# A change to a kernel

A Trainium2 kernel in Tile. Each change is traced through the code before it is run; then its result is given, and at the end why.

## The inputs

From the reference program:

~~~python
D_MODEL = 1024
BATCH = 1
SEQ = 2048
DEPTH = 1
CHUNK = 64
N_META = 16
D_MIX = D_MODEL
HEAD_DIM = 64
LRU_WIDTH = D_MIX // 4
LRU_HEADS = LRU_WIDTH // HEAD_DIM
CONV_A = 4
LRU_C = 8.0
FOX_WIDTH = D_MIX // 2
FOX_HEADS = FOX_WIDTH // HEAD_DIM
Q_BLOCK = 128
RWKV_WIDTH = D_MIX - LRU_WIDTH - FOX_WIDTH
RWKV_HEADS = RWKV_WIDTH // HEAD_DIM
W_RANK = 64
A_RANK = 64
G_RANK = 128
V_RANK = 32
GN_EPS = 64e-5
A_COLS = 2 * LRU_WIDTH
B_COLS = 3 * FOX_WIDTH + FOX_HEADS
C_COLS = 3 * RWKV_WIDTH + W_RANK + A_RANK + G_RANK
D_IN = A_COLS + B_COLS + C_COLS
C_SPLITS = (RWKV_WIDTH, 2 * RWKV_WIDTH, 3 * RWKV_WIDTH, 3 * RWKV_WIDTH + W_RANK, 3 * RWKV_WIDTH + W_RANK + A_RANK)
D_FF = 2816
CONV_F = 3
EPS = 1e-6
kernel_name = "hybrid_lru_fox_rwkv7_stream_block"
~~~

The reference program's inputs, by name, type and shape:

~~~text
x: float32 [1, 2048, 1024]
meta_tokens: float32 [16, 1024]
norm_mix_pre: float32 [1, 1024]
norm_mix_post: float32 [1, 1024]
norm_ffn_pre: float32 [1, 1024]
norm_ffn_post: float32 [1, 1024]
w_in: float32 [1, 1024, 3080]
w_out: float32 [1, 1024, 1024]
lru_conv_w: float32 [1, 4, 256]
lru_conv_b: float32 [1, 256]
lru_gate_a_w: float32 [1, 4, 64, 64]
lru_gate_a_b: float32 [1, 256]
lru_gate_x_w: float32 [1, 4, 64, 64]
lru_gate_x_b: float32 [1, 256]
lru_lambda: float32 [1, 256]
fox_f_bias: float32 [1, 8]
rwkv_mu: float32 [1, 1024]
rwkv_w0: float32 [1, 256]
rwkv_w_up: float32 [1, 64, 256]
rwkv_a0: float32 [1, 256]
rwkv_a_up: float32 [1, 64, 256]
rwkv_g_up: float32 [1, 128, 256]
rwkv_v0: float32 [0, 256]
rwkv_v_down: float32 [0, 256, 32]
rwkv_v_up: float32 [0, 32, 256]
rwkv_k_k: float32 [1, 256]
rwkv_k_a: float32 [1, 256]
rwkv_r_k: float32 [1, 4, 64]
rwkv_ln_w: float32 [1, 256]
rwkv_ln_b: float32 [1, 256]
ffn_up: float32 [1, 1024, 5632]
ffn_conv: float32 [1, 3, 5632]
ffn_down: float32 [1, 2816, 1024]
~~~

## The kernel

This version passes the check below. Parts that the changes do not touch are left out, as marked.

~~~python
from contextlib import ExitStack, nullcontext
import concourse.bass as bass
import concourse.tile as tile
from concourse import mybir
from concourse.masks import make_identity
from concourse._compat import with_exitstack
F32 = mybir.dt.float32
F32R = mybir.dt.float32r
BF16 = mybir.dt.bfloat16
I32 = mybir.dt.int32
AF = mybir.ActivationFunctionType
ALU = mybir.AluOpType
# ... lines 13 to 15 left out
P = 128
D = 1024
KD = D // P
META = 16
SEQ = 2048
# ... lines 21 to 26 left out
NFF = FF // P
class Core:
    def __init__(self, tc, ctx):
# ... lines 30 to 34 left out
        self.const = ctx.enter_context(tc.tile_pool(name="const", bufs=1))
# ... lines 36 to 40 left out
    def n(self, s):
        self.uid += 1
        return f"{s}_{self.uid}"
    def evac(self, out, src):
        self.flip ^= 1
        if self.flip:
            self.acted = self.nc.scalar.activation(out, src, AF.Copy)
        else:
            self.nc.vector.tensor_copy(out, src)
# ... lines 50 to 55 left out
def rsqrt(nc, y, x, t, each=None):
    stt = nc.vector.scalar_tensor_tensor
    nc.vector.tensor_scalar(y.bitcast(I32), x.bitcast(I32), -0.5, RSQRT_SEED, op0=ALU.mult, op1=ALU.add)
    for i in range(3):
        stt(t, y, -0.5, y, op0=ALU.mult, op1=ALU.mult)
        nc.vector.tensor_tensor(t, t, x, op=ALU.mult)
        if each is not None and i == 2:
# ... lines 63 to 66 left out
def rstd_from(nc, v, ss, width, apart=False):
# ... lines 68 to 72 left out
    for _ in range(3):
# ... lines 74 to 80 left out
def rstd_root(core, v, sums, width):
    nc = core.nc
    ms, y = v[:, 0:1], v[:, 2:3]
    nc.vector.tensor_scalar(ms, sums[1], 1.0 / width, EPS, op0=ALU.mult, op1=ALU.add)
    nc.scalar.activation(y, sums[0], AF.Sqrt, scale=1.0 / width, bias=ms)
    nc.vector.reciprocal(y, y)
    return y
def rstd_of(core, v, src, width, junk):
    ss = v[:, 4:5]
    if core.root:
        half = width // 2
        sums = ss, v[:, 5:6]
        for i, acc in enumerate(sums):
            cs = slice(half * i, half * i + half)
            core.nc.scalar.activation(junk[:, cs], src[:, cs], AF.Square, accum_out=acc)
        return rstd_root(core, v, sums, width)
    core.nc.scalar.activation(junk, src, AF.Square, accum_out=ss)
    return rstd_from(core.nc, v, ss, width, core.apart)
def norm_transpose(core, pools, psum, src, rows, gain, pieces, after=nullcontext):
    nc = core.nc
    xt = pools["nt"].tile([P, D], F32, tag="nt_x", name=core.n("xt"))
    nc.sync.dma_start(xt[:rows], src)
    junk = pools["st"].tile([P, D], BF16, tag="stv", name=core.n("xj"))
    v = pools["nt"].tile([P, 6], F32, tag="rs", name=core.n("rs"))
    with after():
        rs = rstd_of(core, v[:rows], xt[:rows], D, junk[:rows])
    nc.vector.scalar_tensor_tensor(xt[:rows], xt[:rows], rs, gain[:rows], op0=ALU.mult, op1=ALU.mult)
    transpose_split(core, psum, xt, rows, pieces)
def transpose_split(core, psum, xt, rows, pieces):
    nc = core.nc
    for k0 in range(0, KD, 4):
        ps = psum.tile([P, 4, P], F32, tag="mm", name=core.n("pst"))
# ... lines 113 to 117 left out
        for hi, lo, c, r0, n in pieces:
            ds_, ss_ = slice(c, c + n), slice(r0, r0 + n)
            nc.scalar.activation(hi[:, ks, ds_], ps[:, :, ss_], AF.Copy)
            nc.vector.tensor_tensor(lo[:, ks, ds_], ps[:, :, ss_], hi[:, ks, ds_], op=ALU.subtract)
def split_load(core, pool, raws, src, shape, tag):
    hi = pool.tile(shape, F32R, tag=tag + "h", name=core.n(tag + "h"))
    lo = pool.tile(shape, F32R, tag=tag + "l", name=core.n(tag + "l"))
    load_parts(core, raws, src, hi[:], lo[:])
    return hi, lo
def load_parts(core, raws, src, hi, lo, behind=()):
    pool, tag, bufs = raws
    raw = pool.tile(list(hi.shape), F32, tag=tag, name=core.n("raw"), bufs=bufs)
    core.loaded = core.nc.sync.dma_start(raw[:], src)
    with ExitStack() as order:
        for ins in behind:
            order.enter_context(core.tc.issue_after(ins.ins))
        core.rounded = core.nc.scalar.activation(hi, raw[:], AF.Copy)
    core.nc.vector.tensor_tensor(lo, raw[:], hi, op=ALU.subtract)
def mm3(nc, out, ah, al, bh, bl, first, last, more=False):
    nc.tensor.matmul(out, ah, bh, start=first, stop=False, skip_group_check=more)
    nc.tensor.matmul(out, ah, bl, start=False, stop=False, skip_group_check=more)
    nc.tensor.matmul(out, al, bh, start=False, stop=last, skip_group_check=more)
def w_in_tokens(part):
    tiles = [(0, META)] + [(META + P * i, P) for i in range(SEQ // P)]
    cuts = ((0, 4, 7), (7, 10, 13), (13, 15, 17))[part]
    return [tiles[a:e] for a, e in zip(cuts, cuts[1:])]
def w_in_norm(core, pools, psum, x, meta, gain, part):
    blocks = []
    for b, tl in enumerate(w_in_tokens(part)):
        t0 = tl[0][0]
        n = sum(r for _, r in tl)
# ... lines 149 to 166 stand in the diff
        pl, tags = (pools["nt"], ("nt_x", "nt_x")) if core.turns % 4 > 1 else (pools["w"], ("wh", "wl"))
        pair = [pl.tile([P, KD, P], F32R, tag=tag, name=core.n(s)) for s, tag in zip(("wh", "wl"), tags)]
    for t, kept in zip(pair, w_in_kept(scr, c0)):
        t = t[:].rearrange("p k c -> p (k c)").bitcast(F32)
        core.loaded = core.nc.sync.dma_start(*((kept, t) if part == 0 else (t, kept)))
    return pair
def w_in_step(core, pools, psum, weights, block, kind, c0, scr):
    nc = core.nc
    wh, wl = weights
    st = pools["st"]
    t0, n, tl, hi, lo = block
    ps = psum.tile([P, 512], F32, tag="mm", name=core.n("psp"))
    for k in range(KD):
        mm3(nc, ps[:, :n], wh[:, k], wl[:, k], hi[:, k], lo[:, k], k == 0, k == KD - 1)
    if kind in ("q", "k"):
        sc = 0.125 if kind == "q" else 1.0
        r0 = c0 - (512 if kind == "q" else 1024)
        oh = st.tile([P, 400], F32R, tag="sth", name=core.n("sth"))
        ol = st.tile([P, 400], F32R, tag="stl", name=core.n("stl"))
        core.acted = nc.scalar.activation(oh[:, :n], ps[:, :n], AF.Copy, scale=sc)
        nc.vector.scalar_tensor_tensor(ol[:, :n], ps[:, :n], sc, oh[:, :n], op0=ALU.mult, op1=ALU.subtract)
        nc.sync.dma_start(scr[kind + "h"][r0 : r0 + P, t0 : t0 + n], oh[:, :n].bitcast(F32))
        nc.sync.dma_start(scr[kind + "l"][r0 : r0 + P, t0 : t0 + n], ol[:, :n].bitcast(F32))
# ... lines 190 to 192 left out
    if kind != "v":
        r0 = c0 if kind == "a" else c0 - 2056 + A_ROWS
        nc.sync.dma_start(scr["p"][r0 : r0 + P, PAD + t0 : PAD + t0 + n], o[:, :n])
        return
    def turn():
        r0 = c0 - 1536
        pt = psum.tile([P, 4, P], F32, tag="mm", name=core.n("psv"))
        for i, (s, rows) in enumerate(tl):
            nc.tensor.transpose(pt[:rows, i], o[:, s - t0 : s - t0 + rows], core.ident[:])
        ot = st.tile([P, 4, P], F32, tag="stv", name=core.n("stv"))
        i0 = 0
        if tl[0][1] < P:
            s, rows = tl[0]
            core.evac(ot[:rows, 0], pt[:rows, 0])
            nc.sync.dma_start(scr["v"][s : s + rows, r0 : r0 + P], ot[:rows, 0])
            i0 = 1
        m = len(tl)
        core.evac(ot[:, i0:m], pt[:, i0:m])
        s = tl[i0][0]
        nc.sync.dma_start(
            scr["v"][s : s + P * (m - i0), r0 : r0 + P].rearrange("(j p) c -> p j c", p=P), ot[:, i0:m]
        )
    return turn
def w_in_gate(core, pools, psum, w_in, blocks, scr, part):
    nc = core.nc
    c0 = 2048
    w = pools["w"].tile([P, KD, P], F32R, tag="wh", name=core.n("fw"))
    flat, kept = w[:].rearrange("p k c -> p (k c)").bitcast(F32), w_in_kept(scr, 3 * D)[0]
    if part == 0:
        raw = pools["st"].tile([P, KD, 8], F32, tag="stv", name=core.n("fraw"))
        nc.sync.dma_start(raw[:], w_in[:, c0 : c0 + 8].rearrange("(k p) c -> p k c", p=P))
        nc.vector.memset(w[:].bitcast(F32), 0.0)
        nc.scalar.activation(w[:, :, 0:8], raw[:], AF.Copy)
        nc.vector.tensor_tensor(w[:, :, 32:40], raw[:], w[:, :, 0:8], op=ALU.subtract)
# ... lines 227 to 233 stand in the diff
            nc.tensor.matmul(ps[:, :n], w[:, k], lo[:, k], start=False, stop=k == KD - 1)
        a = pools["st"].tile([8, 400], F32, tag="sth", name=core.n("fa"))
        nc.scalar.activation(a[:, :n], ps[32:40, :n], AF.Copy)
# ... lines 237 to 246 stand in the diff
    def step(*args):
        after = w_in_step(core, pools, psum, *args, scr)
# ... lines 249 to 254 stand in the diff
            step(w, block, kind, c0)
            yield block is blocks[-1]
    last = [(w_in_weights(core, pools, w_in, c0, scr, part), kind, c0) for kind, c0 in units[-2:]]
    for block in blocks:
        for w, kind, c0 in last:
            step(w, block, kind, c0)
            yield kind == "q" and c0 == last[-1][2]
def scratch(tc, ctx, core):
    dr = ctx.enter_context(tc.tile_pool(name="scr", bufs=1, space=DRAM))
    scr = {
        "p": dr.tile([A_ROWS + C_ROWS, PAD + T], F32, name="scr_p"),
        "v": dr.tile([T, 512], F32, name="scr_v"),
        "f": dr.tile([8, T], F32, name="scr_f"),
        "ch": dr.tile([8, T], F32, name="scr_ch"),
        "cl": dr.tile([8, T], F32, name="scr_cl"),
        "den": dr.tile([8, T], F32, name="scr_den"),
# ... lines 271 to 274 left out
        "part": dr.tile([SEQ, D], F32, name="scr_part"),
        "us": dr.tile([NFF, P, 4 * 512], F32, name="scr_us"),
        "wo": dr.tile([KD, 2, P, D], F32, name="scr_wo"),
# ... lines 278 to 281 left out
        scr[s] = dr.tile([512, T], F32, name="scr_" + s)
# ... lines 283 to 291 left out
    core.future = c.tile([META, META], F32, name="future")
    core.futureb, core.identb = (c.tile([P, P], BF16, name=s) for s in ("futureb", "identb"))
# ... lines 294 to 299 left out
    core.ones_row = c.tile([1, P], F32, name="ones_row")
    nc.vector.memset(core.ones_row[:], 1.0)
    core.ccol = c.tile([P, NKT, NH], F32, name="ccol")
    nc.vector.memset(core.ccol[:], 0.0)
    core.cref = c.tile([P, NKT, NH], F32, name="cref")
    core.ncref = c.tile([1, NKT, NH], F32, name="ncref")
    core.ctail = c.tile([NH, META], F32, name="ctail")
    nc.vector.memset(core.ctail[:], 0.0)
    core.ones_col = c.tile([P, 1], F32R, name="ones_col")
    nc.vector.memset(core.ones_col[:].bitcast(F32), 1.0)
    core.ones_64 = c.tile([META, 64], F32, name="ones_64")
    nc.vector.memset(core.ones_64[:], 1.0)
    core.ones_8 = c.tile([NH, 1], F32, name="ones_8")
    nc.vector.memset(core.ones_8[:], 1.0)
def gate_block(core, R, f_bias, scr, tl):
    nc = core.nc
    t0, n = tl[0][0], sum(r for _, r in tl)
    if t0 == 0:
        core.fb = core.const.tile([NH, 1], F32, name="fb")
# ... lines 319 to 328 left out
    nc.vector.tensor_tensor(x, x, a, op=ALU.subtract)
# ... lines 330 to 339 left out
    nc.scalar.activation(ch, c, AF.Copy, scale=-1.0)
    nc.vector.scalar_tensor_tensor(cl, c, -1.0, ch, op0=ALU.mult, op1=ALU.subtract)
# ... lines 342 to 360 left out
    nc.scalar.activation(core.ncref[:, js].rearrange("p j h -> p (j h)"), ps[0:1, :w], AF.Copy, scale=-1.0)
class Attn:
    ONES = 1
    def __init__(self, core, pool, psum, more, scr):
        self.core, self.pool, self.psum, self.more, self.scr = core, pool, psum, more, scr
# ... lines 366 to 373 left out
        for i in range(self.AHEAD + 1):
            q3 = pool.tile([P, 512], F32R, tag=f"q3_{i}", name=core.n("q3"), bufs=1)
            self.fixed(q3, None, self.ONES)
            self.ring["q3"].append(q3)
            q2 = pool.tile([P, 512], F32R, tag=f"q2_{i}", name=core.n("q2"), bufs=1)
            nc.vector.memset(q2[64:128].bitcast(F32), 0.0)
            self.ring["q2"].append(q2)
# ... lines 381 to 385 left out
            self.ring["k"].append((k1, v1))
    def rear(self, pool, tag):
        k2 = pool.tile([P, 2, KHALF], F32R, tag=tag, name=self.core.n("k2"), bufs=1)
        self.fixed(None, k2, self.ONES)
        self.ring["k2"].append(k2)
    def fixed(self, q, k, ones):
        if q is not None:
# ... lines 393 to 395 left out
        if k is not None:
# ... lines 397 to 409 left out
    def ps(self, tag, bufs):
        return self.psum.tile([P, 512], F32, tag=tag, name=self.core.n(tag), bufs=bufs)
# ... lines 412 to 416 left out
    def keys(self, h, nt):
        nc, scr = self.nc, self.scr
# ... lines 419 to 439 left out
        self.loads.append(values)
        return k1, k2, v1
    def maxima(self, h, b, keys):
        nc, core, scr = self.nc, self.core, self.scr
        k1, k2, v1 = keys
        r = slice(64 * h, 64 * h + 64)
        t0, n, ref = META + 512 * b, 512, 4 * b
# ... lines 447 to 458 left out
        for i, (qo, rows, prior) in enumerate(qt):
# ... lines 460 to 491 left out
    def meta(self, pool):
        nc, core, scr = self.nc, self.core, self.scr
# ... lines 494 to 501 left out
        for t, r0, src in ((k2, 0, "kh"), (q3, 0, "qh"), (k1, 0, "kh"), (k1, 64, "kl"), (q1, 0, "qh"), (q1, 64, "qh"), (q2, 0, "ql")):
            nc.sync.dma_start(t[r0 : r0 + 64].bitcast(F32), heads(src))
        for i, s in enumerate(("ch", "cl")):
# ... lines 505 to 520 left out
        nc.vector.scalar_tensor_tensor(sh[:, 0], sh[:, 0], -1.0, ref, op0=ALU.mult, op1=ALU.subtract)
        tt(sh[:, 1], ref, col, op=ALU.subtract)
# ... lines 523 to 553 left out
    def weights(self, h, b, keys, queries, fill):
        nc, core, scr = self.nc, self.core, self.scr
        k1, k2, v1 = keys
        q1, q2, bias = queries
        t0, n = META + 512 * b, 512
# ... lines 559 to 565 left out
        sums, done = {}, 0
# ... lines 567 to 590 left out
        def group_values(group, ps_, start, end):
            if start:
                sums["po"] = self.psum.tile([P, 512], F32, tag="pv", name=core.n("po"), bufs=1)
# ... lines 594 to 720 left out
        for i, step in enumerate(ready):
# ... lines 722 to 725 left out
        for _ in self.beside:
# ... lines 727 to 729 left out
def columns(core, pool, psum, vecs, name, out=None):
# ... lines 731 to 734 left out
    at = 0
    rows = pool.tile([P, P], F32, tag="colrows", name=core.n("rows"))
# ... lines 737 to 757 left out
CH = 64
# ... lines 759 to 828 left out
class Rwkv:
# ... lines 830 to 835 left out
        self.core, self.pool, self.dpool, self.psum, self.epsum = core, pool, dpool, psum, epsum
        self.scr, self.k = scr, k
# ... lines 838 to 841 left out
    def ps(self):
        return self.psum.tile([P, 512], F32, tag="at", name=self.core.n("rps"), bufs=2)
    def pe(self):
        return self.epsum.tile([P, 512], F32, tag="ae", name=self.core.n("eps"), bufs=1)
    def raw(self, row, c0, c1):
        raw = self.t([P, 2, 260], "raw", bufs=2)[:, :, : c1 - c0]
        self.nc.sync.dma_start(raw, self.scr["p"][row : row + 2 * P, c0:c1].rearrange("(p r) t -> r p t", p=2))
        return raw
    def mixed(self, row, col, c0, n, outs):
        nc, k = self.nc, self.k
        raw = self.raw(C0R + row, c0 - 1, c0 + n)
# ... lines 853 to 857 left out
    def block(self, b):
# ... lines 859 to 861 left out
        c0 = PAD + self.start(b)
        nc, k, core = self.nc, self.k, self.core
# ... lines 864 to 880 left out
        for rows, s, out in ((slice(0, 64), "w0_h", sig), (slice(64, 128), "a0_h", av)):
# ... lines 882 to 891 left out
        rows = min(P, n)
# ... lines 893 to 946 left out
    def chunks(self, b, nch, sg, rav, bk, wc, bon):
        nc, k, core = self.nc, self.k, self.core
# ... lines 949 to 954 left out
        for c0 in range(0, m2, 4):
# ... lines 956 to 1102 left out
        gt, rp = self.t([P, m2, CH], "gt"), rav[:, :, 0]
# ... lines 1104 to 1119 left out
        gain = self.ps().rearrange("p (c a t) -> p c a t", a=2, t=64)
# ... lines 1121 to 1144 left out
        on = og[:R_, 0:4].rearrange("p j t -> p (j t)")[:, : 256 * ntl].rearrange("p (q a t) -> p q a t", a=2, t=P)
        fo = og[:, 8:12].rearrange("p j t -> p (j t)")[:, : 2 * CH * nch].rearrange("p (a t) -> p a t", a=2)
        sm = self.t([P, 4, ntl * 2, 2], "gsm")
        mean, ss, r1, t0 = (sm[:R_, i] for i in range(4))
# ... lines 1149 to 1198 left out
        t0 = self.start(b) + a
# ... lines 1200 to 1243 left out
def lru_block(core, R, scr, k, b):
    nc = core.nc
    t0 = max(0, Rwkv.start(b))
    n = min(T, Rwkv.start(b + 1)) - t0
    c0 = PAD + t0
    tt = nc.vector.tensor_tensor
    stt = nc.vector.scalar_tensor_tensor
    def tl(s):
        return R.t([P, 256], s, bufs=2 if s == "lu" else 1)[:, :n]
    def raw(row, a):
# ... lines 1254 to 1295 left out
        self.core, self.pools, self.wide, self.turn = core, pools, False, -1
# ... lines 1297 to 1304 left out
def w_out_split(core, pool, w_out, scr):
    for k in range(KD):
        raw = pool.tile([P, D], F32, tag="nt_x", name=core.n("raw"))
# ... lines 1308 to 1310 left out
        hi, lo = (pool.tile([P, D], F32R, tag="nt_x", name=core.n("wo")) for _ in range(2))
# ... lines 1312 to 1318 left out
def w_out_load(core, pool, scr):
    nc = core.nc
    wh = pool.tile([P, KD, D], F32R, tag="woh", name="woh", bufs=1)
    wl = pool.tile([P, KD, D], F32R, tag="wol", name="wol", bufs=1)
# ... lines 1323 to 1326 left out
def w_out_tile(core, pool, psum, scr, w, x, meta, gain, s, rows, v, after=(), behind=()):
    nc = core.nc
    wh, wl = w
# ... lines 1330 to 1333 left out
        for ins in after:
# ... lines 1335 to 1364 left out
        core.finished = nc.vector.tensor_tensor(x[:rows, cs], x[:rows, cs], y, op=ALU.add)
def add_scaled(core, pool, halves, gain, x, junk):
    nc = core.nc
    v = pool.tile([P, 8], F32, tag="rs2", name=core.n("rs2"))
    sums = v[:, 4:5], v[:, 5:6]
# ... lines 1370 to 1382 left out
HK = KD // 2
SUPERS = 3
# ... lines 1385 to 1390 left out
    xt = pool.tile([P, D], F32, tag="nt_x", name=core.n("xt"))
    t0 = s + META - HALO
    core.nc.sync.dma_start(xt[:rows], scr["h"][t0 : t0 + rows, :])
    return xt
def ffn_norm(core, psum, xt, s, rows, rs, gain, quarters, sup, after=nullcontext):
# ... lines 1396 to 1417 left out
def ffn_sums(core, q, after=nullcontext):
# ... lines 1419 to 1424 left out
def split(core, hi, lo, src, eng=None):
    core.nc.scalar.activation(hi, src, AF.Copy)
    (eng or core.nc.vector).tensor_tensor(lo, src, hi, op=ALU.subtract)
def ffn_operand(core, pools, q, i):
    core.slot = (getattr(core, "slot", -1) + 1) % len(pools)
# ... lines 1430 to 1433 left out
def up_sums(core, pool, w_up, scr, js):
    nc = core.nc
    tt = nc.gpsimd.tensor_tensor
    n = HK // 2
    for j, z in ((j, n * i) for j in js for i in range(2)):
        t = pool.tile([P, 4, n, P], F32, tag="us", name=core.n("us"))
        for i in range(4):
            r0, c0 = P * (HK * (i % 2) + z), FF * (i // 2) + P * j
            nc.sync.dma_start(t[:, i], w_up[r0 : r0 + n * P, c0 : c0 + P].rearrange("(k p) c -> p k c", p=P))
        g0, g1, v0, v1 = (t[:, i] for i in range(4))
        tt(v1, v0, v1, op=ALU.add)
        for o, x, y in ((v0, g0, v0), (g0, v1, g0), (g1, g1, g0)):
            tt(o, x, y, op=ALU.subtract)
        out = scr["us"][j].rearrange("p (s k c) -> p s k c", s=4, c=P)
        nc.sync.dma_start(out[:, :, z : z + n], t[:])
        yield
# ... lines 1450 to 1464 left out
class UpWeights:
    def __init__(self, core, raws, ring, w_up, scr, j, sup):
        self.core, self.raws, self.ring, self.w_up, self.scr, self.j = core, raws, ring, w_up, scr, j
        self.own = sup == 0 and j not in EARLY
        self.raw = {s: self.load(s) for s in ("g0", "v0", "v1", "g1")} if self.own else {}
    def new(self):
        return self.raws.tile([P, HK, P], F32, tag="uq", name=self.core.n("uq"))
    def load(self, s):
        raw, j = self.new(), self.j
        if s in SUMS:
            src = self.kept(s)
        else:
            r0, c0 = 512 * int(s[1]), FF * (s[0] == "v") + P * j
            src = self.w_up[r0 : r0 + 512, c0 : c0 + P].rearrange("(k p) c -> p k c", p=P)
# ... lines 1479 to 1483 left out
    def operand(self, i):
        core, s = self.core, OPERANDS[i][0]
        if not self.own:
            raw = self.load(s)
        elif s in SUMS:
            x, y, op = SUM_OF[s]
            raw = self.raw[s] = self.raw["v0"] if s == "s3" else self.new()
            core.nc.gpsimd.tensor_tensor(raw[:], self.raw[x][:], self.raw[y][:], op=op)
            core.nc.sync.dma_start(self.kept(s), raw[:])
        else:
            raw = self.raw[s]
# ... lines 1495 to 1498 left out
EARLY = range(1, NFF, 2)
# ... lines 1500 to 1511 left out
def ffn_up(core, raws, ring, pool, banks, w_up, cw, scr, between, tokens):
# ... lines 1513 to 1515 left out
    units = [(sup, j) for sup in range(SUPERS) for j in range(NFF)]
# ... lines 1517 to 1522 left out
    def conv(src, u, j, n):
        y = pool.tile([P, FBLK], F32, tag="uy", name=core.n("uy"), bufs=UY)
        cc = u * NFF + j
        core.taken = nc.scalar.activation(y[:, :n], src[:, 2 : n + 2], AF.Copy, scale=cw[:, 88 + cc : 89 + cc])
        for i in (1, 0):
            core.conved = stt(
                y[:, :n], src[:, i : n + i], cw[:, 44 * i + cc : 44 * i + cc + 1], y[:, :n], op0=ALU.mult, op1=ALU.add
# ... lines 1530 to 1534 left out
        core.pooled = nc.gpsimd.tensor_tensor(v[:, :n], g[:, :n], v[:, :n], op=ALU.mult)
        nc.sync.dma_start(scr["ff"][P * j : P * j + P, b0 : b0 + n], v[:, :n])
    for at, (sup, j) in enumerate(units):
# ... lines 1538 to 1541 left out
        more = at + 1 < len(units)
        if more:
            ahead = UpWeights(core, raws, ring, w_up, scr, *units[at + 1][::-1])
        ws_next, bank = [], {}
        turn ^= 1
        for i, (name, (_, _, at_)) in enumerate(PRODUCTS.items()):
# ... lines 1548 to 1554 left out
            behind = nullcontext()
            if name in ("p1", "p5", "p6"):
                t = s({"p1": "ga", "p5": "vb", "p6": "u2"}[name])
                copied = nc.scalar.activation(t, ps, AF.Copy)
                ga, vb, u2 = (t, None, None) if name == "p1" else (ga, t, None) if name == "p5" else (ga, vb, t)
                if at == 0:
                    behind = core.tc.issue_after(copied.ins)
            with behind:
                if at == 0 and len(ws) < 7:
                    ws.append(own.operand(len(ws)))
                if at == 0 and len(xs) < 7:
                    xs.append(tokens(0, len(xs)))
                if j == NFF - 1 and more:
                    xs[i] = tokens(sup + 1, i)
                if more:
                    ws_next.append(ahead.operand(i))
            if name in ("p1", "p5", "p6"):
                pass
            elif name == "p3":
# ... lines 1574 to 1576 left out
            elif name == "p7":
                tt(vb, ps, vb, op=ALU.add)
                vb = conv(vb, 1, j, n[1])
            elif name == "p2":
# ... lines 1581 to 1584 left out
            else:
                src = ps
                if not more:
                    src = s("ga")
                    nc.scalar.activation(src, ps, AF.Copy)
                va = conv(src, 1, j, n[0])
# ... lines 1591 to 1601 left out
def down_operands(core, raw, slot, w_down, scr, k, some=range(len(DOWN_PRODUCTS))):
    out, of = [], list(DOWN_PRODUCTS.values())
    for i in some:
        s, t = of[i][1], raw()
        if s in DOWN_SUMS:
            a = 512 * DOWN_SUMS.index(s)
            src = scr["ds"][k, :, a : a + 512]
        else:
            r0, c0 = P * (2 * k + int(s[1])), 512 * (s[0] == "r")
            src = w_down[r0 : r0 + P, c0 : c0 + 512]
        core.nc.sync.dma_start(t, src)
        hl = slot()
        split(core, hl[:, 0], hl[:, 1], t, core.nc.gpsimd if i in DOWN_POOLED else None)
        out.append(hl)
    return out
class Down:
    def __init__(self, core, spool, fpool, rpool, epool, psum, scr, gain, out):
        self.core, self.spool, self.fpool, self.rpool, self.epool, self.psum = core, spool, fpool, rpool, epool, psum
        self.scr, self.gain, self.out = scr, gain, out
    def side(self, k, pair):
        core, nc = self.core, self.core.nc
        u = self.fpool.tile([P, 8, P], F32, tag="u", name=core.n("u"))
        src = self.scr["ff"][2 * P * k : 2 * P * (k + 1), 2 * P * pair : 2 * P * (pair + 1)]
        self.loaded = nc.sync.dma_start(
            u[:, 0:4].rearrange("p (j i) t -> p j (i t)", j=2), src.rearrange("(j p) t -> p j t", p=P)
        )
        if k == DOWN_PAIRS:
            fo = self.fpool.tile([P, 2, 4, P], F32R, tag="fo", name=core.n("fo"))
            split(core, fo[:, 0], fo[:, 1], u[:, 0:4])
            return {s: (fo[:, 0, i], fo[:, 1, i]) for i, s in enumerate(("b0", "a0", "b1", "a1"))}
# ... lines 1632 to 1634 left out
        tt(s2, s1, a0, op=ALU.subtract)
        tt(s3, a0, b0, op=ALU.subtract)
        tt(s4, a1, s2, op=ALU.subtract)
        fo = self.fpool.tile([P, 2, 7, P], F32R, tag="fo", name=core.n("fo"))
        split(core, fo[:, 0], fo[:, 1], u[:, 1:8])
        return {s: (fo[:, 0, i], fo[:, 1, i]) for i, s in enumerate(DOWN_SIDE)}
    def bank(self):
        return self.psum.tile([P, 512], F32, tag="dn", name=self.core.n("psd"))
    def pair(self, pair, ks, weights, ahead, rest=None, stored=False, following=None):
        core, nc = self.core, self.core.nc
# ... lines 1645 to 1648 left out
        def products(k, side, some):
            for (name, (s, _)), wk in list(zip(DOWN_PRODUCTS.items(), weights(k)))[some]:
                last = k == ks[-1] and not (rest and name in ("p2", "p3", "p4"))
                mm3(nc, ps[name][:], *side[s], wk[:, 0], wk[:, 1], k == ks[0], last, stored)
        kept = []
        for i, k in enumerate(ks):
            side = self.side(k, pair)
            weights(k)
            ahead(i)
            products(k, side, slice(0, 4))
            kept.append((k, side, slice(4, None)))
            while kept and not (rest and following is None and k == ks[-2]):
                products(*kept.pop(0))
            if stored and i == DOWN_STORED:
                for name, half in zip(("p4", "rb", "p2", "p3"), self.parts):
                    if name == "rb":
                        nc.scalar.activation(ps[name][:], half[:], AF.Copy)
                    else:
                        tt(ps[name][:], ps[name][:], half[:], op=ALU.add)
            if following is not None and k == ks[-DOWN_FETCH]:
                with core.tc.issue_after(self.loaded.ins):
                    self.parts = self.fetch(following)
        if rest:
            side = self.side(DOWN_PAIRS, pair)
            for name, s, c in (("p4", "b", 0), ("rb", "b", 512), ("p2", "a", 0), ("p3", "a", 512)):
                for i in range(2):
                    wh, wl = (rest[i][:, j, c : c + 512] for j in range(2))
                    mm3(nc, ps[name][:], *side[f"{s}{i}"], wh, wl, not stored and name == "rb" and i == 0, i == 1, stored)
# ... lines 1677 to 1680 left out
        nc.scalar.activation(la, ps["p1"][:], AF.Copy)
        nc.scalar.activation(rb, ps["p5"][:], AF.Copy)
        nc.scalar.activation(lb, ps["p7"][:], AF.Copy)
# ... lines 1684 to 1692 left out
    def fetch(self, pair):
        out = []
        for i, c in ((0, 0), (0, 512), (1, 0), (1, 512)):
            t0 = P * (2 * pair + i)
            t = self.rpool.tile([P, 512], F32, tag="dq", name=self.core.n("pt"))
            self.core.nc.sync.dma_start(t[:], self.scr["part"][t0 : t0 + P, c : c + 512])
            out.append(t)
        return out
    def rows(self, pair):
        out = []
        for i in range(2):
            t0 = META + P * (2 * pair + i)
            t = self.spool.tile([P, D], F32, tag="hx", name=self.core.n("hx"))
            self.core.nc.sync.dma_start(t[:], self.scr["h"][t0 : t0 + P, :])
            out.append(t)
        return out
    def first(self, pair, ks, weights, ahead):
        nc = self.core.nc
        for i, halves in zip((1, 0), self.pair(pair, ks, weights, ahead)):
            t0 = P * (2 * pair + i)
            for c, y in enumerate(halves):
                nc.sync.dma_start(self.scr["part"][t0 : t0 + P, 512 * c : 512 * c + 512], y)
    def second(self, pair, ks, weights, ahead, rest, stored, following):
        core, nc = self.core, self.core.nc
        a, b, junk = self.pair(pair, ks, weights, ahead, rest, stored, following)
        with core.tc.issue_after(self.loaded.ins):
            hx = self.rows(pair)
        for i, halves in ((0, b), (1, a)):
            t0 = P * (2 * pair + i)
            for c, done in enumerate(add_scaled(core, self.spool, halves, self.gain, hx[i], junk)):
                if following is None:
                    nc.sync.dma_start(self.out[t0 : t0 + P, 512 * c : 512 * c + 512], done)
            if following is not None:
                nc.sync.dma_start(self.out[t0 : t0 + P, :], hx[i][:])
READY = 13
# ... lines 1728 to 1732 left out
class Beside:
    def __init__(self, pace):
        self.pace, self.due, self.gens = pace, 0.0, []
    def add(self, gen):
        self.gens.append(gen)
    def step(self):
        while self.gens:
            try:
                next(self.gens[0])
                return True
            except StopIteration:
                self.gens.pop(0)
        return False
    def advance(self):
        self.due += self.pace if self.gens else 0.0
        while self.due >= 1.0:
            self.due -= 1.0
            if not self.step():
                break
    def finish(self):
        while self.step():
            pass
def recurrences(core, R, lk, f_bias, scr, blocks, part):
    for blk in blocks:
        gate_block(core, R, f_bias, scr, blk[2])
        yield
    for b in ((0, 1, 2), (3, 4, 5), (6, 7, 8))[part]:
        gen = R.block(b)
        while next(gen) != R.SOLVED:
            yield
        yield from R.ending
        R.ending = gen
        yield from lru_block(core, R, scr, lk, b)
_INS = [
    "x", "meta_tokens", "norm_mix_pre", "norm_mix_post", "norm_ffn_pre", "norm_ffn_post", "w_in", "w_out",
    "lru_conv_w", "lru_conv_b", "lru_gate_a_w", "lru_gate_a_b", "lru_gate_x_w", "lru_gate_x_b", "lru_lambda",
    "fox_f_bias", "rwkv_mu", "rwkv_w0", "rwkv_w_up", "rwkv_a0", "rwkv_a_up", "rwkv_g_up", "rwkv_k_k", "rwkv_k_a",
    "rwkv_r_k", "rwkv_ln_w", "rwkv_ln_b", "ffn_up", "ffn_conv", "ffn_down",
# ... lines 1771 to 1773 left out
def hybrid_block_kernel(ctx: ExitStack, tc: tile.TileContext, args, out):
    a = {s: v[0] if s != "meta_tokens" else v for s, v in args.items()}
    nc = tc.nc
    core = Core(tc, ctx)
    scr = scratch(tc, ctx, core)
    x, meta = a["x"], a["meta_tokens"]
    out = out[0]
    base = core.const
    def run(gen):
        for _ in gen:
            pass
    def pool(es, name, bufs, **kw):
        return es.enter_context(tc.tile_pool(name=name, bufs=bufs, **kw))
    right = {"side": "right"}
    early = {"reuse_waits": "tile"}
    def spread(pl, vec, name):
        t = pl.tile([P, D], F32, tag=name, name=name)
        nc.sync.dma_start(t[:], vec.rearrange("(o n) -> o n", o=1).broadcast_to([P, D]))
        return t
    rsv = base.tile([P, 6 * len(FFN_TILES)], F32, name="rsv")
    cw = base.tile([P, 3 * 2 * NFF], F32, name="ffn_cols")
    with ExitStack() as p1:
        core.const = pool(p1, "const1", 1)
        dp = pool(p1, "dp", 2, space=DRAM)
        rec = ExitStack()
        ps_rw = pool(rec, "ps_rw", 2, space=PSUM, **right)
        ps_ae = pool(rec, "ps_ae", 1, space=PSUM, **right)
        rc = pool(rec, "rc", 1, **right)
        gp = pool(rec, "gp", 1, **right)
        rp = pool(rec, "rp", 1, **right)
        with ExitStack() as p1a:
            ps_mm = pool(p1a, "ps_mm", 5, space=PSUM)
            g_pre = spread(pool(p1a, "gpre", 1), a["norm_mix_pre"], "g_pre")
            pools = {"xn": pool(p1a, "xn", 1), "nt": pool(p1a, "nt", 4), "w": pool(p1a, "w", 2), "st": pool(p1a, "st", 2)}
            sums = up_sums(core, pool(p1a, "us", 1), a["ffn_up"], scr, EARLY)
            split_out = w_out_split(core, pools["nt"], a["w_out"], scr)
            following = w_in_norm(core, pools, ps_mm, x, meta, g_pre, 0)
            for part in range(3):
                blocks = following
                if part == 0:
                    zeros = pools["st"].tile([P, PAD], F32, tag="sth", name="zeros")
                    nc.vector.memset(zeros[:], 0.0)
# ... lines 1816 to 1827 stand in the diff
                            s[5:]: (v.rearrange("h d -> (h d)") if s == "rwkv_r_k" else v)
                            for s, v in a.items() if s.startswith("rwkv_")
                        },
                    )
                    lk = lru_consts(
                        core, gp, ps_ae,
                        {
                            "conv_w": a["lru_conv_w"], "conv_b": a["lru_conv_b"], "ga_w": a["lru_gate_a_w"],
                            "ga_b": a["lru_gate_a_b"], "gx_w": a["lru_gate_x_w"], "gx_b": a["lru_gate_x_b"],
                            "lam": a["lru_lambda"],
                        },
# ... lines 1839 to 1844 stand in the diff
                for whole in units:
                    if whole and i == READY + 1:
                        beside.add(recurrences(core, R, lk, a["fox_f_bias"], scr, blocks, part))
                    beside.advance()
                    if not whole:
                        continue
                    if part == 1 and i > 1:
                        next(split_out, None)
                    if part and i % 2 == 0:
                        with tc.issue_after(core.loaded.ins):
                            next(sums, None)
                    i += 1
                run(sums) if part == 2 else None
                if part < 2:
                    following = w_in_norm(core, pools, ps_mm, x, meta, g_pre, part + 1)
        beside.finish()
        for _ in R.ending:
            pass
        rec.close()
        p2 = ExitStack()
        ps_wo = [pool(p2, "ps_wo", 2, space=PSUM, **right)]
        with ExitStack() as p1b:
# ... lines 1867 to 1873 left out
    with ExitStack() as p3:
# ... lines 1875 to 1881 left out
        tiles = [
            [(i, f, r) for i, (f, r) in enumerate(FFN_TILES) if f < FBLK * 2 * s + FBLK + FN and f + r > FBLK * 2 * s]
# ... lines 1884 to 1886 left out
        with p2:
            ps_wo.append(pool(p2, "ps_wo2", 1, space=PSUM, **right))
# ... lines 1889 to 1895 left out
            for i, (f, rows) in enumerate(FFN_TILES):
                with tc.issue_after(at.steps[-2].ins) if i in HELD else nullcontext():
                    rs[i] = w_out_tile(
                        core, wp, banks, scr, w, x, meta, g_post, f + META - HALO, rows,
# ... lines 1900 to 1905 left out
                if i == LATE:
                    with tc.issue_after(core.finished.ins):
                        at.later.pop()[2]()
                for _ in range(NORMS if i > LATE else 0):
                    if todo:
                        q, f, rows = todo.pop(0)
# ... lines 1912 to 1915 left out
        ps_f.append(pool(p3, "ps_f1", 3, space=PSUM, **early))
# ... lines 1917 to 1919 left out
        sums, ws, down, fetched = [iter(())], {}, [], []
        def fetch():
            if todo:
                q, f, rows = todo.pop(0)
                fetched.append((q, f, rows, ffn_fetch(core, np_, scr, f, rows)))
        def slot():
            down.append(down.pop(0))
            home = down[-1]
            return home.tile([P, 2, 512], F32R, tag="dw", name=core.n("dw")) if hasattr(home, "tile") else home
        def between(sup, j):
            for _ in range(1 + (j % 4 == 3) if sup else 0):
# ... lines 1931 to 1936 left out
            elif j == 1:
                kept = qp.tile([P, DOWN_KEPT, 2, 512], F32R, tag="q", name=core.n("qd"))
                down.extend(kept[:, i] for i in range(DOWN_KEPT))
                down.append(gf.tile([P, 2, 512], F32R, tag="g_fpre", name=core.n("kd"))[:])
            elif sup == SUPERS:
                if j in DOWN_FROM:
                    raw = lambda: tmp.tile([P, 512], F32, tag="uq", name=core.n("raw"))[:]
                    k = DOWN_FROM.index(j)
                    some = range(min(len(DOWN_PRODUCTS), len(down) - len(DOWN_PRODUCTS) * k))
                    ws[k] = down_operands(core, raw, slot, a["ffn_down"], scr, k, some)
            elif fetched:
                q, f, rows, xt = fetched.pop(0)
                fetch()
                behind = lambda: tc.issue_after(core.conved.ins)
                if rs[q] is None:
# ... lines 1952 to 1954 left out
                    for half, acc in enumerate(sums_):
                        with tc.issue_after(core.taken.ins):
# ... lines 1957 to 1962 left out
                if not fetched:
                    sums.append(ffn_sums(core, quarters[sup], lambda: tc.issue_after(core.pooled.ins)))
            else:
                for _ in range(2):
                    next(sums[-1], None)
        later = down_sums(core, tmp, a["ffn_down"], scr, lambda: tc.issue_after(core.pooled.ins))
        ffn_up(
            core, tmp, uw, up, ps_f, a["ffn_up"], cw, scr, between,
            lambda sup, i: ffn_operand(core, xo, quarters[sup], i),
        )
    with ExitStack() as p4:
# ... lines 1974 to 1977 left out
        g_fpost = dpe.tile([P, D], F32, tag="gain", name="g_fpost")
        dpo = pool(p4, "dpo", 2, **early)
        dws = [pool(p4, f"dw{i}", n, **early) for i, n in enumerate(DOWN_SLOTS[:2])]
        dpe = [dpe] * 2 + [pool(p4, "dpe1", 1, **early)] * 3
        dwn = pool(p4, "dwn", 1, **early)
        dws += [pool(p4, f"dw{i + 2}", n, **early) for i, n in enumerate(DOWN_SLOTS[2:])]
        down[:0] = [dws[i] for i, n in DOWN_TURNS for _ in range(n)]
        steps = Down(core, dpo, dpf, dwr, dpe, ps_d, scr, g_fpost, out)
        pairs = SEQ // (2 * P)
        ended = core.taken.ins, core.conved.ins
        def weights(k):
            have = ws.setdefault(k, [])
            if len(have) < len(DOWN_PRODUCTS):
                raw = lambda: dwr.tile([P, 512], F32, tag="dq", name=core.n("raw"))[:]
                with ExitStack() as behind:
                    for ins in ended if k in range(*DOWN_HELD) else ():
                        behind.enter_context(tc.issue_after(ins))
                    some = range(len(have), len(DOWN_PRODUCTS))
                    have += down_operands(core, raw, slot, a["ffn_down"], scr, k, some)
            return have
        rest = []
        for i in range(2):
            rest.append(dwn.tile([P, 2, D], F32R, tag=f"r{i}", name=core.n("dwn")))
        for pair in range(pairs - 1):
            def ahead(i):
                if pair == DOWN_REST and i == DOWN_AHEAD:
                    for i, t in enumerate(rest):
                        at = P * (2 * DOWN_PAIRS + i)
                        with tc.issue_after(steps.loaded.ins):
                            load_parts(core, (dpo, "hx", None), a["ffn_down"][at : at + P, :], t[:, 0], t[:, 1])
            steps.first(pair, range(DOWN_CUT), weights, ahead)
            if pair == 1:
                gain = a["norm_ffn_post"].rearrange("(o n) -> o n", o=1).broadcast_to([P, D])
                nc.sync.dma_start(g_fpost[:], gain)
        def ahead(i):
            k = DOWN_CUT + i - DOWN_AHEAD
            if k in range(DOWN_CUT, DOWN_PAIRS):
                with tc.issue_after(steps.loaded.ins):
                    weights(k)
        steps.second(pairs - 1, range(DOWN_PAIRS), weights, ahead, rest, False, 0)
        for pair in range(pairs - 1):
            following = pair + 1 if pair < pairs - 2 else None
            steps.second(pair, range(DOWN_CUT, DOWN_PAIRS), weights, lambda i: None, rest, True, following)
def kernel(**inputs):
# ... lines 2022 to 2024 left out
    from concourse import mybir as _mybir
    from concourse.bass_utils import run_bass_kernel_spmd as _run
    nc = _bacc.Bacc("TRN2", target_bir_lowering=False, num_devices=1, dynamic_dma_scratch_size=2048)
    arrays, args = {}, {}
    for name in _INS:
        a = _np.ascontiguousarray(inputs[name])
        arrays[f"in_{name}_dram"] = a
        args[name] = nc.dram_tensor(
            f"in_{name}_dram", a.shape, _mybir.dt.from_np(a.dtype), kind="ExternalInput"
        ).ap()
    shape, dtype = _OUTS[0]
    out = nc.dram_tensor("out_0_dram", shape, _mybir.dt.from_np(_np.dtype(dtype)), kind="ExternalOutput").ap()
# ... lines 2037 to 2040 left out
~~~

## The check

Each version is built for the chip and then run in the instruction-level simulator with its race detector on. The run must end, and the outputs must be finite and agree with the reference within bounds. A version can fail by a data race, a semaphore race, a deadlock, NaN or inf, wrong values, a read of memory that it has not written, or a refusal by the build. The simulator fills memory that was never written with NaN and refuses most reads of bytes that still belong to an earlier tile. Tile gives a tile its slot at its first write; tiles of one tag take their slots in the order in which the code first writes them, while other ready work may be reordered; a deadlock over slots is found when the kernel is built.

## Change 1, to the kernel above

~~~diff
--- before.py
+++ after.py
@@ -149,18 +149,32 @@
         hi = pools["xn"].tile([P, KD, n], F32R, tag=f"xh{b}", name=core.n("xh"))
         lo = pools["xn"].tile([P, KD, n], F32R, tag=f"xl{b}", name=core.n("xl"))
         blocks.append((t0, n, tl, hi, lo))
-    for t0, n, tl, hi, lo in blocks:
-        for s, rows in tl:
-            src = meta if s < META else x[s - META : s - META + rows, :]
-            late = part == 1 and (s, rows) not in blocks[0][2][:2]
-            after = (lambda: core.tc.issue_after(core.rounded.ins)) if late else nullcontext
-            norm_transpose(core, pools, psum, src, rows, gain, [(hi, lo, s - t0, 0, rows)], after)
+    def tile(block, s, rows):
+        t0, _, _, hi, lo = block
+        src = meta if s < META else x[s - META : s - META + rows, :]
+        late = part == 1 and (s, rows) not in blocks[0][2][:2]
+        after = (lambda: core.tc.issue_after(core.rounded.ins)) if late else nullcontext
+        norm_transpose(core, pools, psum, src, rows, gain, [(hi, lo, s - t0, 0, rows)], after)
+    core.unturned = []
+    for block in blocks:
+        for s, rows in block[2]:
+            if part == 0 and block is blocks[1]:
+                core.unturned.append((block, s, rows))
+            else:
+                tile(block, s, rows)
+    core.turn_tile = lambda: tile(*core.unturned.pop(0))
     return blocks
 def w_in_kept(scr, c0):
     return scr["wk"][c0 // P]
-def w_in_weights(core, pools, w_in, c0, scr, part):
-    if part == 0:
-        src = w_in[:, c0 : c0 + P].rearrange("(k p) c -> p k c", p=P)
+def w_in_weights(core, pools, w_in, c0, scr, part, inside=False):
+    src = w_in[:, c0 : c0 + P].rearrange("(k p) c -> p k c", p=P)
+    if inside:
+        pair = hi, lo = [pools["w"].tile([P, KD, P], F32R, tag=s, name=core.n(s)) for s in ("wh", "wl")]
+        raw = lo[:].bitcast(F32)
+        core.loaded = core.nc.sync.dma_start(raw, src)
+        core.rounded = core.nc.scalar.activation(hi[:], raw, AF.Copy)
+        core.nc.vector.tensor_tensor(lo[:], raw, hi[:], op=ALU.subtract)
+    elif part == 0:
         pair = split_load(core, pools["w"], (pools["nt"], "nt_x", None), src, [P, KD, P], "w")
     else:
         core.turns += part == 2
@@ -227,7 +241,7 @@
         nc.sync.dma_start(kept, flat)
     else:
         nc.sync.dma_start(flat, kept)
-    for t0, n, tl, hi, lo in blocks:
+    def products(t0, n, tl, hi, lo):
         ps = psum.tile([P, 512], F32, tag="mm", name=core.n("psf"))
         for k in range(KD):
             nc.tensor.matmul(ps[:, :n], w[:, k], hi[:, k], start=k == 0, stop=False)
@@ -237,10 +251,9 @@
         o = pools["st"].tile([8, 400], F32, tag="stl", name=core.n("fo"))
         nc.vector.tensor_tensor(o[:, :n], ps[0:8, :n], a[:, :n], op=ALU.add)
         nc.sync.dma_start(scr["f"][:, t0 : t0 + n], o[:, :n])
-    yield False
-    yield True
+    return products
 def w_in_part(core, pools, psum, w_in, blocks, scr, part):
-    yield from w_in_gate(core, pools, psum, w_in, blocks, scr, part)
+    gate = w_in_gate(core, pools, psum, w_in, blocks, scr, part)
     units = [("c", 2056 + P * i) for i in range(8)] + [("a", P * i) for i in range(4)]
     units += [(s, c + P * i) for s, c in (("k", 1024), ("v", 1536), ("q", 512)) for i in range(4)]
     waiting = [None]
@@ -249,6 +262,24 @@
         if waiting[0]:
             waiting[0]()
         waiting[0] = after
+    if part == 0:
+        firsts = [(w_in_weights(core, pools, w_in, c0, scr, part, True), kind, c0) for kind, c0 in units[:2]]
+        for i, block in enumerate(blocks):
+            gate(*block)
+            yield i > 0
+            for w, kind, c0 in firsts:
+                step(w, block, kind, c0)
+                if i == 0:
+                    core.turn_tile()
+                yield i > 0
+            while core.unturned:
+                core.turn_tile()
+        del units[:2]
+    else:
+        for block in blocks:
+            gate(*block)
+        yield False
+        yield True
     for kind, c0 in units[:-2]:
         w = w_in_weights(core, pools, w_in, c0, scr, part)
         for block in blocks:
@@ -1816,12 +1847,16 @@
                     for r in range(0, A_ROWS + C_ROWS, P):
                         nc.gpsimd.dma_start(scr["p"][r : r + P, 0:PAD], zeros[:])
                 units = w_in_part(core, pools, ps_mm, a["w_in"], blocks, scr, part)
-                for _ in range(READY if part == 0 else 0):
+                for i in range(READY if part == 0 else 0):
                     while not next(units):
                         pass
+                    if i == 4:
+                        begun = core.loaded.ins
                 if part == 0:
                     attn_consts(core)
                     shared, core.const = core.const, rc
+                    p1c = ExitStack()
+                    p1c.enter_context(tc.issue_after(begun))
                     rk = rwkv_consts(
                         core, gp, ps_ae,
                         {
@@ -1839,6 +1874,7 @@
                     )
                     core.const = shared
                     columns(core, gp, ps_ae, [a["ffn_conv"].rearrange("i (r p) -> (i r) p", p=P)], "", cw)
+                    p1c.close()
                     R = Rwkv(core, rp, dp, ps_rw, ps_ae, scr, rk)
                     beside = Beside(PACE)
                 i = READY + 1 if part == 0 else 1
~~~

### Trace

**Step 1. The hunks in order.**
- `w_in_norm`: part 0 defers the norm/transpose of block 1's tiles into `core.unturned`, and `core.turn_tile` pops one. Tags `nt_x`, `stv`, `rs`, PSUM `mm`.
- `w_in_weights`: the new `inside` path loads raw data into the `wl` tile, rounds it into `wh` and subtracts in place. Tags `wh`, `wl` of `pools["w"]`.
- `w_in_gate`: becomes a plain function that writes `fw` (tag `wh`) and returns `products`, which uses one `mm` bank, `sth` and `stl` per block.
- `w_in_part`: in part 0 two weight pairs are loaded first, then each block is worked through gate, first unit, second unit, with `turn_tile` between them.
- Driver: records `begun` at the fifth whole unit and puts the constants behind it with `issue_after`.

**Step 2. Deferred tiles: is each turned once, and before it is read?**
`cuts[0] = (0, 4, 7)` gives block 0 tiles 0 to 3 and block 1 tiles 4 to 6, so `core.unturned` holds 3 entries. In the loop's first trip (i = 0), `if i == 0: core.turn_tile()` runs after each of the two steps, which takes 2. Then `while core.unturned` takes the third. On i = 1 the list is empty and the `while` does nothing. In code order `gate(*blocks[1])` comes after all three, so every column of `xh1` and `xl1` has a writer before its reader. `tile` closes over `part` and `gain` of the part 0 call, and the calls happen before `w_in_norm` runs for part 1. The indexing is sound.

**Step 3. The `inside` load: is its in-place use legal?**
`raw = lo[:].bitcast(F32)`; the DMA writes all of `lo`, ScalarE reads it into `hi`, then VectorE does `tensor_tensor(lo[:], raw, hi[:], op=ALU.subtract)`. Output and first input are the same bytes at the same offsets, both 4-byte types, all in SBUF from partition 0. The Trainium skill's page on VectorE warns of partial overlap in the two-port modes, but it says `tensor_tensor` has no such mode, and this overlap is exact. ScalarE's read precedes the overwrite as a tracked dependency. The later store `dma_start(kept, t)` reads the finished parts: it comes after both writes in code order, a tracked dependency. This closes the question of the overlap.

**Step 4. How many tiles of tag `wh` are alive at once?**
The pool is `"w": pool(p1a, "w", 2)`, and no `bufs=` stands on any of these tiles, so `wh` has 2 slots and `wl` has 2.

First writes of `wh` in code order for part 0:
1. `fw` in `w_in_gate`: `nc.vector.memset(w[:].bitcast(F32), 0.0)`. It takes slot 0.
2. `hi` of unit ("c", 2056), written by `core.rounded = core.nc.scalar.activation(hi[:], raw, AF.Copy)`. It takes slot 1.
3. `hi` of unit ("c", 2184). No slot is free, so it needs the release of `fw` or of the first `hi`.

`wl` carries only two tiles here, since `fw` has no `wl`, so both fit.

**Step 5. When can `fw` or the first `hi` be released?**
A release depends on all accessors of the tile. The accessors of `fw` are the matmuls of `products`, called by `gate(*block)` in the trip for block 0 and again in the trip for block 1. The accessors of the first `hi` are the steps on block 0 and on block 1. So neither slot comes free before block 1's matmuls are done. In the old code the gate finished both blocks before any unit's weights were asked for, so `fw` was released without help from a unit.

**Step 6. Can block 1's gate or first-unit matmuls run ahead of the second unit on block 0?**
If ready work could be moved forward, `gate(*blocks[1])` might run before `step(w2, block 0)`, release `fw` and break the wait. The PSUM tag `mm` decides this. `ps_mm` has 5 banks, and tiles of one tag are first written in code order:
- block 0's gate: `psf`
- unit 1 on block 0: `psp`
- first `turn_tile`: two `pst` (k0 = 0 and 4)
- unit 2 on block 0: `psp`, whose first write is `matmul(..., wh[:, 0], ...)` on the third `wh` tile
- second `turn_tile`: two `pst`
- third `turn_tile`: two `pst`
- block 1's gate: `psf`
- unit 1 on block 1: `psp`

The `psf` of block 1 stands behind unit 2's `psp`. It may not be first written until that `psp` has been, whatever number of banks is free.

There is a second hold. Block 1's gate reads `xh1` and `xl1` over all `n` columns, and two of the three tiles that fill them pass through `pst` banks also behind unit 2's `psp`.

**Step 7. The cycle, link by link.**
Third `wh` tile's first write → needs slot 0 or 1 of `wh` → needs `gate(*blocks[1])` finished (for `fw`) or unit 1's step on block 1 (for the first `hi`) → each needs an `mm` tile placed after unit 2's `psp` on block 0 → that `psp` is first written by a matmul that reads the third `wh` tile. Every link comes from a printed line, and none depends on timing. A different order of the other ready work opens no exit.

**Step 8. Could unit 2 avoid the `wh` slots?**
The call is `w_in_weights(core, pools, w_in, c0, scr, part, True)` for `units[:2]`, and its `inside` branch allocates `tag=s ... for s in ("wh", "wl")` from `pools["w"]`. The branch that borrows `nt_x` is only for the later parts. There is no exit here.

**Step 9. The driver, briefly.**
Whole units: the trip i = 0 yields False three times, and i = 1 yields True three times (gate and two units). That replaces one for the gate and two for the units, so `READY = 13` still counts the same. At index 4 `core.loaded` is a weight load or later, so `begun` is bound before `issue_after(begun)`. `p1c.close()` ends the block after `columns`. Nothing here breaks the cycle or precedes it. The later parts run `gate` over all blocks first and then yield False and True, as many as the old generator did.

**Step 10. Weighing.**
The indexing, the overlap in the in-place split and the unit count hold. The fault is three simultaneously needed `wh` tiles on two slots, with the only releases lying behind the third tile's own use through the `mm` order. It is certain on every schedule and is met while slots are given out. The forecast is a deadlock over slots, found when the kernel is built.

Verdict before the run: it deadlocks (chance of passing: 4 in 100).

### Result

The version deadlocked.

~~~text
DeadlockException: Deadlock detected!
Tile rwix_297_2301 (needed by I-2302, InstTensorCopy from kernel.py::1036) is waiting for a slot of tag 'rw_ix' of pool 'rp' (bufs=1); all of that tag's slots are held by rwix_218_1792.
Tile rwxf_477_3683 (needed by I-3684, InstMemset from kernel.py::1065) is waiting for a slot of tag 'rw_xf' of pool 'rp' (bufs=1); all of that tag's slots are held by rwxf_304_2385.
Tile wh_29_277 (needed by I-280, InstActivation from kernel.py::175) is waiting for a slot of tag 'wh' of pool 'w' (bufs=2); all of that tag's slots are held by fw_25_263, wh_27_270.
Tile raw_76_657 (needed by I-658, InstDMACopy from kernel.py::130) is waiting for a slot of tag 'nt_x' of pool 'nt' (bufs=4); all of that tag's slots are held by raw_62_529, raw_69_593, xt_43_391, xt_48_420.
Tile rwsq_162_1460 (needed by I-1461, InstTensorCopy from kernel.py::365) is waiting for a slot of tag 'rw_sq' of pool 'rp' (bufs=1); all of that tag's slots are held by rwsq_149_1395.
If the tiles on a line above must be live at the same time, raise bufs= for their tag or give some of them another tag.
  line 2073, in kernel: with _tile.TileContext(nc, schedule_with_timeline_sim=True) as tc:
~~~

## Why change 1 failed

Another version passed the same check. Against the failing version:

~~~diff
--- before.py
+++ after.py
@@ -166,11 +166,10 @@
     return blocks
 def w_in_kept(scr, c0):
     return scr["wk"][c0 // P]
-def w_in_weights(core, pools, w_in, c0, scr, part, inside=False):
+def w_in_weights(core, pools, w_in, c0, scr, part, raw=None):
     src = w_in[:, c0 : c0 + P].rearrange("(k p) c -> p k c", p=P)
-    if inside:
+    if raw is not None:
         pair = hi, lo = [pools["w"].tile([P, KD, P], F32R, tag=s, name=core.n(s)) for s in ("wh", "wl")]
-        raw = lo[:].bitcast(F32)
         core.loaded = core.nc.sync.dma_start(raw, src)
         core.rounded = core.nc.scalar.activation(hi[:], raw, AF.Copy)
         core.nc.vector.tensor_tensor(lo[:], raw, hi[:], op=ALU.subtract)
@@ -230,7 +229,8 @@
 def w_in_gate(core, pools, psum, w_in, blocks, scr, part):
     nc = core.nc
     c0 = 2048
-    w = pools["w"].tile([P, KD, P], F32R, tag="wh", name=core.n("fw"))
+    home, tag = ("w", "wh") if part else ("us", "us")
+    w = pools[home].tile([P, KD, P], F32R, tag=tag, name=core.n("fw"))
     flat, kept = w[:].rearrange("p k c -> p (k c)").bitcast(F32), w_in_kept(scr, 3 * D)[0]
     if part == 0:
         raw = pools["st"].tile([P, KD, 8], F32, tag="stv", name=core.n("fraw"))
@@ -263,7 +263,11 @@
             waiting[0]()
         waiting[0] = after
     if part == 0:
-        firsts = [(w_in_weights(core, pools, w_in, c0, scr, part, True), kind, c0) for kind, c0 in units[:2]]
+        raws = pools["rp"].tile([P, 2, KD, P], F32, tag="rw_e", name=core.n("raw"))
+        firsts = [
+            (w_in_weights(core, pools, w_in, c0, scr, part, raws[:, i]), kind, c0)
+            for i, (kind, c0) in enumerate(units[:2])
+        ]
         for i, block in enumerate(blocks):
             gate(*block)
             yield i > 0
@@ -1836,7 +1840,8 @@
             ps_mm = pool(p1a, "ps_mm", 5, space=PSUM)
             g_pre = spread(pool(p1a, "gpre", 1), a["norm_mix_pre"], "g_pre")
             pools = {"xn": pool(p1a, "xn", 1), "nt": pool(p1a, "nt", 4), "w": pool(p1a, "w", 2), "st": pool(p1a, "st", 2)}
-            sums = up_sums(core, pool(p1a, "us", 1), a["ffn_up"], scr, EARLY)
+            pools["us"], pools["rp"] = pool(p1a, "us", 1), rp
+            sums = up_sums(core, pools["us"], a["ffn_up"], scr, EARLY)
             split_out = w_out_split(core, pools["nt"], a["w_out"], scr)
             following = w_in_norm(core, pools, ps_mm, x, meta, g_pre, 0)
             for part in range(3):
~~~

Tag `wh` of pool `"w"` has 2 slots (`pool(p1a, "w", 2)`), and the change keeps three of its tiles in use together: `fw` from `w_in_gate`, then a `hi` for each of `units[:2]`. The message has `wh_29` waiting for `InstActivation`, with `fw_25` and `wh_27` holding both slots.

Each holder is read again for block 1, by `gate(*block)` and by `step(w, block, kind, c0)`. Those reads write `mm` banks placed after the second unit's `psp` for block 0. That `psp` is first written by matmuls reading `wh_29`, and tiles of one tag are first written in code order, so the wait closes on itself. Deferred tiles of block 1 whose `pst` banks come after that `psp` hold the gate too. The `nt_x`, `rw_ix`, `rw_xf` and `rw_sq` lines are likely queued behind this.

The deciding rule, code-order first writes against `bufs`, comes from the stated check; the holders come from the message. In the kernel before the change the gate finished both blocks before any unit's weights were requested, so `fw` left its slot.

The repair's `home, tag = ("w", "wh") if part else ("us", "us")`, with the pool of `up_sums` now also kept as `pools["us"]`, moves `fw` away in part 0. Two `hi` tiles then fit two slots: a cure. The repair also loads the raw weights into a tile of tag `rw_e` instead of `lo`, which leaves the count of `wh` tiles as it was.

On a chip. The build stops while the instructions are being ordered, so no program exists and nothing reaches a chip.

The trace in hindsight. Steps 4 to 7 decided it: three `wh` tiles on two slots, with both releases behind the third tile's own `psp`. Recounted: three deferred tiles, two `pst` each, one `pst` pair before unit 2's `psp` and two after it, as step 6 lists. The message confirms the holders and the waiting activation, and the passing version settles that the deferral itself and the new order of gate and units can be scheduled with `fw` off tag `wh` and the raw weights loaded into `rw_e`. The links of step 7 rest on printed lines.

To carry over. When a loop is turned inside out so that several weight tiles serve every block, count the tiles of each tag that must live across blocks against `bufs`, including a helper's tile under the same tag, and check whether their last readers need PSUM tiles queued behind the waiting tile's own use.
